# A change to a kernel

A Trainium2 kernel in Tile. Each change is traced through the code before it is run; then its result is given, and at the end why.

## The inputs

From the reference program:

~~~python
D_MODEL = 1024
BATCH = 1
SEQ = 512
DEPTH = 1
ROPE_THETA = 500000.0
POS_OFFSET_MAX = 4096
MLA_HEADS = 8
MLA_NOPE = 64
MLA_ROPE = 32
MLA_V = 64
Q_LORA = 256
KV_LORA = 128
ATTN_QBLOCK = 128
MOBA_HEADS = 8
MOBA_HD = 64
MOBA_ROT = MOBA_HD // 4
MOBA_BLOCK = 256
MOBA_TOPK = 3
MOBA_QCHUNK = 128
MIX_WIDTH = MLA_HEADS * MLA_V + MOBA_HEADS * MOBA_HD
IN_COLS = Q_LORA + KV_LORA + MLA_ROPE + 3 * MOBA_HEADS * MOBA_HD
N_EXPERTS = 32
MOE_TOPK = 4
D_FF = 1024
SWIGLU_LIMIT = 7.0
SWIGLU_ALPHA = 1.702
MOE_BLOCK = 128
DN_ALPHA = (2.0 * DEPTH) ** 0.25
DN_BETA = (8.0 * DEPTH) ** -0.25
kernel_name = 'hymba_mla_moba_gptoss_deepnorm'
~~~

The reference program's inputs, by name, type and shape:

~~~text
x: float32 [1, 512, 1024]
positions: int32 [1, 512]
w_in: float32 [1, 1024, 1952]
q_a_norm: float32 [1, 256]
w_q_b: float32 [1, 256, 768]
kv_a_norm: float32 [1, 128]
w_kv_b: float32 [1, 128, 1024]
w_o: float32 [1, 1024, 1024]
ln1_g: float32 [1, 1024]
ln1_b: float32 [1, 1024]
w_router: float32 [1, 1024, 32]
b_router: float32 [1, 32]
w_gate: float32 [1, 32, 1024, 1024]
b_gate: float32 [1, 32, 1024]
w_up: float32 [1, 32, 1024, 1024]
b_up: float32 [1, 32, 1024]
w_down: float32 [1, 32, 1024, 1024]
b_down: float32 [1, 32, 1024]
ln2_g: float32 [1, 1024]
ln2_b: float32 [1, 1024]
~~~

## The kernel

This version passes the check below. Parts that the changes do not touch are left out, as marked.

~~~python
import math
from contextlib import ExitStack
import numpy as np
import concourse.bass as bass
import concourse.tile as tile
from concourse import mybir
from concourse._compat import with_exitstack
F32 = mybir.dt.float32
F32R = mybir.dt.float32r
BF16 = mybir.dt.bfloat16
I32 = mybir.dt.int32
AF = mybir.ActivationFunctionType
ALU = mybir.AluOpType
AX = mybir.AxisListType
PSUM = bass.MemoryType.PSUM
DRAM = bass.MemoryType.DRAM
P = 128
T = 512
NT = T // P
D = 1024
KD = D // P
E = 32
FF = 1024
DN_ALPHA = 2.0 ** 0.25
NLARGE = 16
NFIX = 1
NEG = -1.0e30
NBMAX = 64
RANK_OF_STEP = [0, 1]
# ... lines 30 to 32 left out
LARGE = [r < NLARGE for r in RANK_OF_STEP]
_C = {}
def _const_array():
    cols = []
    def put(name, a):
        a = np.asarray(a, np.float32)
        off = sum(c.shape[1] for c in cols)
        _C[name] = (off, a.shape[1])
        cols.append(a)
    p = np.arange(P)
    put("ident", np.eye(P))
    put("iota", np.tile(np.arange(T)[None, :], (P, 1)))
    ia = (500000.0 ** (-np.arange(0, 32, 2) / 32.0)).astype(np.float32)
    ib = (500000.0 ** (-np.arange(0, 16, 2) / 16.0)).astype(np.float32)
    put("invrow", np.tile(np.concatenate([ia, ib])[None, :], (P, 1)))
# ... lines 48 to 55 left out
    put("keyrow", np.tile(key[None, :], (P, 1)))
# ... lines 57 to 64 left out
    put("seqrow", np.tile(seq[None, :], (P, 1)))
    put("iodup", np.tile(np.concatenate([np.arange(64)] * 2 + [np.arange(64, 96)] * 4)[None, :], (P, 1)))
    put("j64", np.tile((64.0 * np.arange(8))[None, :], (P, 1)))
    return np.ascontiguousarray(np.concatenate(cols, 1))
CONST = _const_array()
def _const_bf16():
    import ml_dtypes
    p = np.arange(P)
    a = np.concatenate([np.eye(P), np.where(p[None, :] <= p[:, None], 0.0, NEG), p[:, None] < p[None, :],
                        np.ones((P, P))], 1)
    return np.ascontiguousarray(a.astype(ml_dtypes.bfloat16))
CONSTB = _const_bf16()
@with_exitstack
def kernel_body(ctx: ExitStack, tc: tile.TileContext, a: dict, out: bass.AP, dbg=None):
    nc = tc.nc
    dbg = dbg or {}
    V, S, G, PE = nc.vector, nc.scalar, nc.gpsimd, nc.tensor
    cp = ctx.enter_context(tc.tile_pool(name="cp", bufs=1))
    ring = ctx.enter_context(tc.tile_pool(name="ring", bufs=8))
    dr = ctx.enter_context(tc.tile_pool(name="dr", bufs=1, space=DRAM))
    def rtile(name, dt=F32):
        return ring.tile([P, 4096], dt, tag="ring", name=name)
    NW = CONST.shape[1]
    x1d = dr.tile([T, D], F32, name="x1d")
    hxh, hxl = rtile("hxh", F32R), rtile("hxl", F32R)
    hq, hk, hwk, hwv, hat, hpt = (rtile(n) for n in ("hq", "hk", "hwk", "hwv", "hat", "hpt"))
    def k8(ap):
        return ap.rearrange("p (k t) -> p k t", k=KD)
# ... lines 93 to 101 left out
    cst = cp.tile([P, NW], F32, name="cst")
    def C(name):
        o, n = _C[name]
        return cst[:, o:o + n]
    post = cp.tile([P, NT], I32, name="post")
    gT = cp.tile([P, 3], F32, name="gT")
    cstb = cp.tile([P, 4, P], BF16, name="cstb")
    identb, cmaskb, ustrb, onesb = (cstb[:, i, :] for i in range(4))
    epst = cp.tile([P, 3], F32, name="epst")
    dumm = epst[:, 2:3]
    tokc = cp.tile([P, NT, 2], BF16, name="tokc")
# ... lines 113 to 127 left out
    ident = C("ident")
    V.memset(epst[:, 0:1], 1e-6)
    V.memset(epst[:, 1:2], 1e-5)
    pp = ctx.enter_context(tc.tile_pool(name="pp", bufs=8, space=PSUM))
    def bank(name):
        return pp.tile([P, 512], F32, tag="b", name=name)
    pE = tc.alloc_tile_pool(name="pE", bufs=1, side="right")
    qkT = pE.tile([P, 8, T], F32, name="qkT")
    vmo = pE.tile([P, NT, 512], F32, name="vmo")
    pB = tc.alloc_tile_pool(name="pB", bufs=1)
    def wsplit(src, n, name):
        h = pB.tile([P, 512], F32R, tag="wh", name="h" + name, bufs=3)
        l = pB.tile([P, 512], F32R, tag="wl", name="l" + name, bufs=3)
        S.copy(h[:, 0:n], src)
        V.tensor_tensor(l[:, 0:n], src, h[:, 0:n].bitcast(F32), ALU.subtract)
        return h, l
    def proj_k(ps, k, h, l, n, ts_=range(NT)):
        for t in ts_:
            o = ps[t][:, 0:n]
            tt = slice(t * P, (t + 1) * P)
            PE.matmul(o, xh[:, k, tt], h[:, 0:n], start=(k == 0), stop=False)
            PE.matmul(o, xh[:, k, tt], l[:, 0:n], start=False, stop=False)
            PE.matmul(o, xl[:, k, tt], h[:, 0:n], start=False, stop=(k == KD - 1))
    INV2PI = 1.0 / (2.0 * math.pi)
    MAGIC = 12582912.0
# ... lines 153 to 155 left out
        for dst, sh, off in ((sn, 0.0, 0.0), (cn, 0.25, math.pi / 2)):
# ... lines 157 to 167 left out
    cs = pB.tile([P, 2, NT, 24], F32, name="cs")
    posf = pB.tile([P, NT], F32, name="posf")
    ang = pB.tile([P, NT, 24], F32, name="ang")
    nb0 = pB.tile([P, NT, 24], F32, name="nb0")
    sins = []
    def trig():
        V.tensor_copy(posf, post)
        V.tensor_tensor(ang, posf.unsqueeze(2).to_broadcast([P, NT, 24]),
                        C("invrow").unsqueeze(1).to_broadcast([P, NT, 24]), ALU.mult)
        yield from sincos(ang, nb0, cs[:, 1], cs[:, 0])
        V.tensor_scalar(angT, posb_i, C("invT"), None, ALU.mult)
        yield from sincos(angT, nbT, sinT, cosT)
    angT = hk[:, 512:1024]
    nbT = hk[:, 1024:1536]
    sinT = pB.tile([P, T], F32, name="sinT")
    cosT = pB.tile([P, T], F32, name="cosT")
# ... lines 184 to 194 left out
    class Proj:
        def __init__(self):
            self.pend = []
            self.spl = {}
            self.left = 3 * KD * 2
            self.steps = self.gen()
        def adv(self, n=1):
            for _ in range(n):
                next(self.steps, None)
        def split(self, g):
            if g >= 3 * KD or g in self.spl:
                return
            if g == 2 * KD:
                assert prep_done[0]
                nc.sync.dma_start(wV, a["wB"][2])
            w = (wQ, wK, wV)[g // KD]
            self.spl[g] = wsplit(w[:, g % KD, :], 512, f"s{g}")
# ... lines 212 to 234 left out
        def evac(self, ci, t, ps):
# ... lines 236 to 238 left out
            tok = pB.tile([P, 512], F32, tag="tok", name=f"tok{ci}_{t}", bufs=4)
            S.activation(tok, ps, AF.Copy, scale=0.125 if ci == 0 else 1.0)
            tv = tok.rearrange("p (h d) -> p h d", h=8)
            u = pB.tile([P, 8, 2, 8], F32, tag="ropu", name=f"ru{ci}_{t}")
            w_ = pB.tile([P, 8, 2, 8], F32, tag="ropw", name=f"rw{ci}_{t}")
# ... lines 244 to 251 left out
            def tr():
                pt = bank(f"ptok{ci}_{t}")
                for j in range(4):
                    PE.transpose(pt[:, j * P:(j + 1) * P], tok[:, j * P:(j + 1) * P], ident)
                V.tensor_copy(qkT[:, ci * 4:ci * 4 + 4, t * P:(t + 1) * P],
                              pt.rearrange("p (j q) -> p j q", j=4))
            self.pend.append(tr)
    pj = Proj()
    lat = pB.tile([P, NT, 416], F32, name="lat")
    latT = pB.tile([P, 3, T], F32, name="latT")
    junk = pB.tile([P, 256], BF16, name="junk")
    ss = pB.tile([P, 2, NT], F32, name="ss")
    kro = pB.tile([P, NT, 4, 32], F32, name="kro")
    krt = pB.tile([P, 4, NT, 16], F32, name="krt")
    SC_A = 1.0 / math.sqrt(96.0)
# ... lines 267 to 270 left out
    for dst in sins:
# ... lines 272 to 334 left out
    class Unit:
        count = 0
        def __init__(self, pr, i, pool):
            self.pr, self.i, self.pool = pr, i, pool
            self.n = (i + 1) * P
            self.un = Unit.count
            Unit.count += 1
            self.tg = f"{pr}_{i}"
        def scores(self):
# ... lines 344 to 357 left out
            nmrs = pool.tile([P, 4], F32, tag="nm", name="nm" + tg, bufs=3)
            self.nm, self.rs = nmrs[:, 0:2], nmrs[:, 2:4]
            self.pb = pb0 if self.un % 2 else pool.tile([P, 2, T], F32, tag="pb", name="pb" + tg)
# ... lines 361 to 365 left out
        def norm(self):
            n = self.n
            V.reciprocal(self.rs, self.rs)
            for s in range(2):
                V.tensor_scalar(self.pb[:, s, :n], self.pb[:, s, :n], self.rs[:, s:s + 1], None, ALU.mult)
        def trans(self):
            n, i = self.n, self.i
            self.PT = PTb[self.un % 2]
            for s in range(2):
                pt = bank(f"pt{self.tg}_{s}")
                for j in range(i + 1):
                    PE.transpose(pt[:, j * P:(j + 1) * P], self.pb[:, s, j * P:(j + 1) * P], ident)
                if s == 0:
                    V.tensor_copy(self.PT[:, s, 0:n], pt[:, 0:n])
                else:
                    S.copy(self.PT[:, s, 0:n], pt[:, 0:n])
        def av(self):
            pr, i = self.pr, self.i
            pv = bank("av" + self.tg)
            v, hh = (vml, pr) if pr < 4 else (vmo, pr - 4)
            for j in range(i + 1):
                for s in range(2):
                    c0 = (2 * hh + s) * 64
                    PE.matmul(pv[64 * s:64 * s + 64, 0:P], v[:, j, c0:c0 + 64],
                              self.PT[:, s, j * P:(j + 1) * P], start=(j == 0), stop=(j == i))
            S.copy(attnT[:, pr, i * P:(i + 1) * P], pv[:, 0:P])
            if pr >= 4:
                moba_av[i] += 1
    pipe = [None, None]
    def run_units(units, fill, flush=False):
        for u in units + ([None, None] if flush else []):
            p1, p2_ = pipe
# ... lines 398 to 421 left out
        last = t == NT - 1
# ... lines 423 to 433 left out
    def mix_to(n):
        while mix_pos[0] < n and mix_step():
            pass
    def bfill(u, w):
        if u.pr >= 4 or u.i == 3:
            pj.adv(100)
            while pj.pend:
                pj.pend.pop(0)()
            if u.pr >= 4 and w:
                mix_to(min(3, u.pr - 3))
        else:
            pj.adv(1)
    run_units([Unit(pr, i, pB) for pr, i in seqB], bfill)
    pB.release()
    accp = ctx.enter_context(tc.tile_pool(name="accp", bufs=1))
    acc = accp.tile([P, NT, D], F32, name="acc")
    RT = accp.tile([P, NT, 5, E], BF16, name="RT")
    PG = accp.tile([P, NT, 2 * E], F32, name="PG")
    TTr = accp.tile([P, T], F32R, name="TT")
    TT = TTr.bitcast(F32)
    psel = accp.tile([96, E], BF16, name="psel")
    ordi = accp.tile([1, E], I32, name="ordi")
    nbi = accp.tile([1, 1], I32, name="nbi")
    cnt = accp.tile([P, E + 1], F32, name="cnt")
    rank = accp.tile([P, 1], F32, name="rank")
    capc = accp.tile([P, 1], F32, name="capc")
    nbc = accp.tile([P, 1], F32, name="nbc")
    b3 = accp.tile([96, 2, FF], BF16, name="b3")
    br = accp.tile([P, E], F32, name="br")
    maskd = accp.tile([P, NT, 4, E], BF16, name="maskd")
    pg = accp.tile([P, NT, 4, E], F32, name="pg")
    p2 = tc.alloc_tile_pool(name="p2", bufs=1)
    lng = p2.tile([P, 2, D], F32, name="lng")
    wr = p2.tile([P, KD, E], F32, name="wr")
# ... lines 468 to 471 left out
    def load_acc(t):
        nc.sync.dma_start(acc[:, t, :], a["x"][t * P:(t + 1) * P, :])
# ... lines 474 to 479 left out
    def wload(src, e, name, nchunk=1):
        sv = src[e].rearrange("o (p k) f -> p (o k f)", p=P)
        ts = []
        for h in range(2):
            w = rtile(f"{name}{h}")
            n = 4096 // nchunk
            for c in range(nchunk):
                nc.sync.dma_start(w[:, n * c:n * c + n], sv[:, 4096 * h + n * c:4096 * h + n * c + n])
            ts.append(w.rearrange("p (k f) -> p k f", k=4))
        return ts
    e0 = bass.ds(0, 1)
    early = [wload(a["w_gate"], e0, "wg0"), wload(a["w_up"], e0, "wu0")]
    def bias_prep(i):
        bs = bst[i]
        S.copy(b3[:, i], bs)
        V.tensor_tensor(bs[32:64], bs[32:64], b3[32:64, i], ALU.subtract)
        V.tensor_tensor(bs[64:96], bs[64:96], b3[64:96, i], ALU.subtract)
        yield
        S.copy(b3[32:64, i], bs[32:64])
        S.copy(b3[64:96, i], bs[64:96])
        yield
        V.tensor_tensor(bs[64:96], bs[64:96], b3[64:96, i], ALU.subtract)
        S.copy(b3[64:96, i], bs[64:96])
        yield
    def layer_norm(z, dst, gb, t, pool):
        st = pool.tile([P, 2, 6], F32, tag="lnst", name=f"lnst{t}", bufs=2)
        mv = pool.tile([P, 2], F32, tag="lnmv", name=f"lnmv{t}", bufs=2)
        nb = pool.tile([P, 1], F32, tag="lnnb", name=f"lnnb{t}", bufs=2)
# ... lines 508 to 521 left out
    iota = C("iota")
    def gen_ln(t):
        while t not in mix_done:
            yield
        z = acc[:, t, :]
        x1 = p2.tile([P, D], F32, tag="x1", name=f"x1_{t}")
# ... lines 528 to 531 left out
        x1T = p2.tile([P, KD, P], F32, tag="x1T", name=f"x1T{t}")
# ... lines 533 to 545 left out
        ls = p2.tile([P, P], F32, tag="ls", name=f"ls{t}")
        V.tensor_copy(ls, pl[:, 0:P])
        S.activation(z, x1, AF.Copy, scale=DN_ALPHA)
# ... lines 549 to 551 left out
        lg = p2.tile([P, E], F32, tag="lg", name=f"lg{t}")
# ... lines 553 to 556 left out
        mx = p2.tile([P, 8], F32, tag="mx8", name=f"mx8{t}")
        mi = p2.tile([P, 8], mybir.dt.uint32, tag="mi8", name=f"mi8{t}")
        tv = p2.tile([P, 4], F32, tag="tv", name=f"tv{t}")
        tsn = p2.tile([P, 2], F32, tag="ts", name=f"ts{t}")
        ts, nv0 = tsn[:, 0:1], tsn[:, 1:2]
        mif = p2.tile([P, 4], F32, tag="mif", name=f"mif{t}")
        eq = p2.tile([P, 4, E], F32, tag="eq", name=f"eq{t}")
# ... lines 564 to 586 left out
    def chain(*gs):
        for g in gs:
            yield from g
    lnq = chain(gen_ln(0), gen_ln(1), gen_ln(2), gen_ln(3))
    bq = chain(bias_prep(0), bias_prep(1))
    def cfill(u, w):
# ... lines 593 to 607 left out
        if u.i == 3 and q >= 4:
            next(lnq, None)
    run_units([Unit(pr, i, p2) for i in range(1, NT) for pr in range(4, 8)], cfill, True)
    S.activation(dumm, epst[:, 0:1], AF.Sqrt)
    if "attnT" in dbg:
        nc.sync.dma_start(dbg["attnT"], attnT)
    mix_to(KD * NT)
    early.append(wload(a["w_down"], e0, "wd0"))
    tk = C("tokid")
    G.tensor_copy(tokc[:, :, 0], tk[:, 0:NT])
    G.tensor_copy(tokc[:, :, 1], tk[:, NT:])
    G.tensor_copy(RT[:, :, 0, :], tk[:, 0:NT].unsqueeze(2).to_broadcast([P, NT, E]))
    G.tensor_copy(RT[:, :, 1, :], tk[:, NT:].unsqueeze(2).to_broadcast([P, NT, E]))
    for _ in lnq:
        pass
    p2.release()
    pE.release()
    p3 = ctx.enter_context(tc.tile_pool(name="p3", bufs=1))
    def ps_gu(name):
        return bank(name)
    def ps_tr(name):
        return bank(name).rearrange("p (a b) -> p a b", a=4)
    def ps_cb(name):
        return [bank(f"{name}c{c}") for c in range(2)]
    bd3 = p3.tile([96, D], F32R, name="bd3")
    Y = [p3.tile([P, 2, 512], F32R, name=f"Y{i}") for i in range(2)]
    Z = [p3.tile([P, 4, 256], F32R, name=f"Z{i}") for i in range(2)]
    ip = p3.tile([P, 2], F32, name="ip")
    iz = p3.tile([P, 4], F32, name="iz")
    Yo = [z_.rearrange("p a b -> p (a b)").rearrange("p (a b) -> p a b", a=2) for z_ in Z]
    ipo = iz[:, 0:2]
    def bdown_load():
        bds = []
        for h, tag in enumerate(("g512", "sg")):
            b = p3.tile([P, 512], F32, tag=tag, name=f"bds{h}")[0:96]
            for r in range(3):
                nc.sync.dma_start(b[32 * r:32 * r + 32], a["b_down"][:, 512 * h:512 * h + 512])
            bds.append(b)
        return bds
    def bdown_prep(bds):
        for h in range(2):
            hs = slice(512 * h, 512 * h + 512)
            S.copy(bd3[:, hs], bds[h])
            V.tensor_tensor(bd3[32:64, hs], bds[h][32:64], bd3[32:64, hs].bitcast(F32), ALU.subtract)
    def route_oh(n, posc, large):
        No = 256 if large else 128
        oh = p3.tile([P, NT, 256], BF16, tag="oh", name=f"oh{n}")
        V.tensor_tensor(oh[:, :, 0:No], C("iodup")[:, 0:No].unsqueeze(1).to_broadcast([P, NT, No]),
                        posc.to_broadcast([P, NT, No]), ALU.is_equal)
        return oh
    def route_tiles(n):
        xs = p3.tile([P, 2, 8], F32, tag="xs", name=f"xs{n}", bufs=3)
        ix = p3.tile([P, 2], F32, tag="ix", name=f"ix{n}", bufs=4)
        gt = p3.tile([P, 2], F32, tag="gt", name=f"gt{n}", bufs=4)
        ii = p3.tile([96, 1], I32, tag="ii", name=f"ii{n}", bufs=3)
        return xs, ix, gt, ii
    def route_mm(px, oh, rhs_t, large, n):
        for c in range(2 if large else 1):
            for t in range(NT):
                PE.matmul(px[:, 8 * c:8 * c + n], oh[:, t, 128 * c:128 * c + 128], rhs_t(t),
                          start=(t == 0), stop=(t == NT - 1))
    def gather(n, ii, ix, large):
        Cn = 96 if large else 64
        V.tensor_copy(ii[0:64], ix[0:64, 0:1])
        if large:
            V.tensor_copy(ii[64:96], ix[64:96, 1:2])
        xg = p3.tile([96, D], F32, tag="xg", name=f"xg{n}")
        G.indirect_dma_start(out=xg[0:Cn], out_offset=None, in_=x1d,
                             in_offset=bass.IndirectOffsetOnAxis(ap=ii[0:Cn], axis=0))
        return xg
    def route(n, oh, rhs_t, large):
        px = ps_tr(f"px{n}").rearrange("p a b -> p (a b)")
        route_mm(px, oh, rhs_t, large, 5)
        nx = 2 if large else 1
        xs, ix, gt, ii = route_tiles(n)
        V.tensor_copy(xs[:, 0:nx, 0:5], px[:, 0:16].rearrange("p (a b) -> p a b", a=2)[:, 0:nx, 0:5])
        V.tensor_tensor(ix[:, 0:nx], xs[:, 0:nx, 0], xs[:, 0:nx, 1], ALU.add)
        V.tensor_reduce(gt[:, 0:nx], xs[:, 0:nx, 2:5], AX.X, ALU.add)
        return gather(n, ii, ix, large), ix, gt
    def load_x(n, xg, large):
        Cn = 96 if large else 64
        xgT = p3.tile([P, KD, 96], F32, tag="xgT", name=f"xgT{n}", bufs=2)
        xv = xg.rearrange("n (p k) -> n k p", k=KD)
        for h in range(2):
            pt = ps_tr(f"pxg{n}{h}")
            for j in range(4):
                PE.transpose(pt[:, j, 0:Cn], xv[0:Cn, 4 * h + j, :], ident[0:Cn, 0:Cn])
            S.copy(xgT[:, 4 * h:4 * h + 4, 0:Cn], pt[:, :, 0:Cn])
        return xgT
    def mat64(ps, xt, w, sel, brow, rot=0, ks=range(KD)):
        for k in ks:
            for c in range(2):
                hf = c ^ rot
                PE.matmul(ps[64 * c:64 * c + 64, :], xt[:, k, 0:64], w[k // 4][:, k % 4, hf * 512:(hf + 1) * 512],
                          start=(k == 0), stop=(k == KD - 1 and brow is None))
        if brow is not None and ks[-1] == KD - 1:
            for c in range(2):
                PE.matmul(ps[64 * c:64 * c + 64, :], sel.to_broadcast([96, 64]), brow[:, c * 512:(c + 1) * 512],
                          start=False, stop=True)
    def mat32(o, xt, w, sel, brow, ks=range(KD)):
        for k in ks:
            for c in range(4):
                PE.matmul(o[32 * c:32 * c + 32, :], xt[:, k, 64:96], w[k // 4][:, k % 4, c * 256:(c + 1) * 256],
                          start=(k == 0), stop=False)
        if ks[-1] == KD - 1:
            for c in range(4):
                PE.matmul(o[32 * c:32 * c + 32, :], sel.to_broadcast([96, 32]), brow[:, c * 256:(c + 1) * 256],
                          start=False, stop=True)
    def matd32(ps, ht, wd, lam):
        for k in range(KD):
            for c in range(4):
                q = (c - lam) % 4
                PE.matmul(ps[32 * c:32 * c + 32, 0:256], ht[:, k, :], wd[k // 4][:, k % 4, q * 256:(q + 1) * 256],
                          start=(k == 0), stop=(k == KD - 1))
    def swi_g1(n, pgt, N):
        g = p3.tile([P, N], F32, tag=f"g{N}", name=f"g{n}")
        sg = p3.tile([P, 512], F32, tag="sg", name=f"sg{n}")[:, 0:N]
        V.tensor_scalar(g, pgt, 7.0, None, ALU.min)
        S.activation(sg, g, AF.Sigmoid, scale=1.702)
        return g, sg
    def swi_g2(g, sg):
        V.tensor_tensor(g, g, sg, ALU.mult)
    def swi_u(n, g, pup, N):
        u = p3.tile([P, 512], F32, tag="sg", name=f"u{n}") if N == 512 else \
            p3.tile([P, N], F32, tag=f"u{N}", name=f"u{n}")
        V.tensor_scalar(u, pup, 7.0, -7.0, ALU.min, ALU.max)
        V.scalar_tensor_tensor(u, u, 1.0, g, ALU.add, ALU.mult)
        return u
    class Combine:
        def __init__(self, pair, grp, t, first):
            self.pair, self.grp, self.t, self.first = pair, grp, t, first
        def prep(self):
            ts_ = slice(self.t * P, (self.t + 1) * P)
            self.ohp = p3.tile([P, 2, P], F32R, tag="ohp", name=f"ohp{self.pair}_{self.t}")
            for c in range(2):
                V.tensor_scalar(self.ohp[:, c, :], iota[:, ts_], ip[:, c:c + 1], None, ALU.is_equal)
            if self.grp is not None:
                self.ohz = p3.tile([P, 4, P], F32R, tag="ohz", name=f"ohz{self.pair}_{self.t}")
                for q in range(4):
                    V.tensor_scalar(self.ohz[:, q, :], iota[:, ts_], iz[:, q:q + 1], None, ALU.is_equal)
        def mm(self):
            ts_ = slice(self.t * P, (self.t + 1) * P)
            self.cb = cb = ps_cb(f"cb{self.pair}_{self.t}")
            if self.first:
                for c in range(2):
                    PE.matmul(cb[c], TTr[0:96, ts_], bd3[:, c * 512:(c + 1) * 512], start=True, stop=False)
            for c in range(2):
                for pi in range(2):
                    PE.matmul(cb[c], self.ohp[:, c, :], Y[pi][:, c, :],
                              start=(not self.first and pi == 0), stop=(self.grp is None and pi == 1))
            if self.grp is not None:
                for q in range(4):
                    for pi in range(2):
                        PE.matmul(cb[q // 2][:, (q % 2) * 256:(q % 2 + 1) * 256], self.ohz[:, q, :],
                                  Z[pi][:, q, :], start=False, stop=(pi == 1 and q % 2 == 1))
        def add(self):
            for c in range(2):
                av = acc[:, self.t, c * 512:(c + 1) * 512]
                V.tensor_tensor(av, av, self.cb[c], ALU.add)
    def combine_single(n, t):
        cb = ps_cb(f"cs{n}_{t}")
        ts_ = slice(t * P, (t + 1) * P)
        ohp = p3.tile([P, 2, P], F32R, tag="ohp", name=f"ohs{n}_{t}", bufs=1)
        for c in range(2):
            V.tensor_scalar(ohp[:, c, :], iota[:, ts_], ipo[:, c:c + 1], None, ALU.is_equal)
        for c in range(2):
            r = slice(64 * c, 64 * c + 64)
            for pi in range(2):
                PE.matmul(cb[c], ohp[r, c, :], Yo[pi][r, c, :], start=(pi == 0), stop=(pi == 1))
        for c in range(2):
            av = acc[:, t, c * 512:(c + 1) * 512]
            V.tensor_tensor(av, av, cb[c], ALU.add)
    def emit_y(pd, ix, gt, par, Yt, ipt):
        for c in range(2):
            r = slice(64 * c, 64 * c + 64)
            hf = c ^ par
            S.activation(Yt[0][r, hf, :], pd[r], AF.Copy, scale=gt[r, 0:1])
            V.scalar_tensor_tensor(Yt[1][r, hf, :], pd[r], gt[r, 0:1], Yt[0][r, hf, :].bitcast(F32),
                                   ALU.mult, ALU.subtract)
            V.tensor_copy(ipt[r, hf:hf + 1], ix[r, 0:1])
    def transpose_h(n, h):
        hT = p3.tile([P, KD, 64], F32, tag="hT", name=f"hT{n}")
        pt = ps_tr(f"pht{n}")
        for j in range(4):
            PE.transpose(pt[:, j, :], h[:, j * P:(j + 1) * P], ident)
        S.copy(hT.rearrange("p (c j) n -> p c j n", c=2), pt.rearrange("p j (c n) -> p c j n", c=2))
        return hT
    nop2 = lambda: None
    def step_small(n, par, xt, sel, wg, wu, wd, ix, gt, cbs, pre=nop2, mid=nop2):
        if cbs:
            cbs[0].prep()
        pre()
        pg_ = ps_gu(f"pg{n}")
        mat64(pg_, xt, wg, sel, b3[:, 0, :])
        g, sg = swi_g1(n, pg_, 512)
        mid()
        if cbs:
            cbs[0].mm()
            cbs[1].prep()
            cbs[0].add()
            cbs[1].mm()
        swi_g2(g, sg)
        if cbs:
            cbs[2].prep()
            cbs[1].add()
        pu_ = ps_gu(f"pu{n}")
        mat64(pu_, xt, wu, sel, b3[:, 1, :])
        h = swi_u(n, g, pu_, 512)
        if cbs:
            cbs[2].mm()
            cbs[3].prep()
        hT = transpose_h(n, h)
        if cbs:
            cbs[2].add()
            cbs[3].mm()
            cbs[3].add()
        pd = ps_gu(f"pd{n}")
        mat64(pd, hT, wd, None, None, par)
        emit_y(pd, ix, gt, par, Y, ip)
    def step_large(n, par, lam, xt, sel, wg, wu, wd, ix, gt, pre, mid, mid2):
        pre()
        pg_ = ps_gu(f"pg{n}")
        pgz = ps_gu(f"pgz{n}")
        mat64(pg_, xt, wg, sel, b3[:, 0, :], ks=range(0, 4))
        mat32(pgz[:, 0:256], xt, wg, sel, b3[:, 0, :], range(0, 4))
        mat64(pg_, xt, wg, sel, b3[:, 0, :], ks=range(4, KD))
        g, sg = swi_g1(n, pg_, 512)
        mat32(pgz[:, 0:256], xt, wg, sel, b3[:, 0, :], range(4, KD))
        swi_g2(g, sg)
        mid()
        gz, sgz = swi_g1(f"z{n}", pgz[:, 0:256], 256)
        pu_ = ps_gu(f"pu{n}")
        mat64(pu_, xt, wu, sel, b3[:, 1, :])
        swi_g2(gz, sgz)
        h = swi_u(n, g, pu_, 512)
        puz = ps_gu(f"puz{n}")
        mat32(puz[:, 0:256], xt, wu, sel, b3[:, 1, :], range(0, 4))
        hT = transpose_h(n, h)
        mat32(puz[:, 0:256], xt, wu, sel, b3[:, 1, :], range(4, KD))
        mid2()
        h32 = swi_u(f"z{n}", gz, puz[:, 0:256], 256)
        pd = ps_gu(f"pd{n}")
        mat64(pd, hT, wd, None, None, par, range(0, 5))
        hT3 = p3.tile([P, KD, 32], F32, tag="hT3", name=f"hT3{n}")
        pt = ps_tr(f"pht3{n}")
        for j in range(2):
            PE.transpose(pt[:, j, :], h32[:, j * P:(j + 1) * P], ident)
        S.copy(hT3.rearrange("p (q j) n -> p q j n", j=2),
               pt[:, 0:2, :].rearrange("p j (q n) -> p q j n", n=32))
        mat64(pd, hT, wd, None, None, par, range(5, KD))
        emit_y(pd, ix, gt, par, Y, ip)
        pd2 = ps_gu(f"pd2{n}")
        matd32(pd2, hT3, wd, lam)
        for c in range(4):
            r = slice(32 * c, 32 * c + 32)
            q = (c - lam) % 4
            S.activation(Z[0][r, q, :], pd2[r, 0:256], AF.Copy, scale=gt[r, 1:2])
            V.scalar_tensor_tensor(Z[1][r, q, :], pd2[r, 0:256], gt[r, 1:2], Z[0][r, q, :].bitcast(F32),
                                   ALU.mult, ALU.subtract)
            V.tensor_copy(iz[r, q:q + 1], ix[r, 1:2])
    def ov_mat(ps, xt, src, es, sel, brow):
        sv = src[es].rearrange("o (p k) f -> p (o k f)", p=P)
        w = [outb.rearrange("p (k f) -> p k f", k=4)] * 2
        for h in range(2):
            nc.sync.dma_start(outb, sv[:, 4096 * h:4096 * h + 4096])
            mat64(ps, xt, w, sel, brow, ks=range(4 * h, 4 * h + 4))
    def overflow(nv):
        tbd = dr.tile([NBMAX, P, 10], F32, name="tbd")
        ob = tailbuf[:, 2048:4096]
        tb = ob[:, 0:NBMAX * 10].rearrange("p (b f) -> p b f", f=10)
        ind = ob[:, 1024:1024 + NBMAX]
        t2 = ob[:, 1152:1152 + NBMAX]
        cum = ob[:, 1280:1281]
        cue = ob[:, 1281:1282]
        nb_ = ob[0:32, 1284:1285]
        us = ob[0:32, 1408:1536].rearrange("p (a e) -> p a e", a=4)
        on = ob[0:32, 1700:1700 + P]
        bi = iota[:, 0:NBMAX]
        V.memset(on, 1.0)
        V.memset(tb, 0.0)
        V.tensor_copy(us, ustrb[0:32, 0:32].unsqueeze(1).to_broadcast([32, 4, 32]))
        px = ps_tr("ovc").rearrange("p a b -> p (a b)")
        PE.matmul(px[:, 0:1], us.rearrange("p a e -> p (a e)"), nbc[0:32], start=True, stop=True)
        V.tensor_copy(cum, px[:, 0:1])
        V.tensor_tensor(cue, cum, nbc, ALU.add)
# ... lines 893 to 895 left out
        V.tensor_copy(tb[0:96, :, 8], ind[0:96])
        V.tensor_scalar(t2, bi, cum, 64.0, ALU.subtract, ALU.mult)
        V.tensor_scalar(t2, t2, capc, None, ALU.add)
        V.tensor_tensor(t2, t2, ind, ALU.mult)
        ps = ps_tr("ovs").rearrange("p a b -> p (a b)")
        PE.matmul(ps[:, 0:NBMAX], on, t2[0:32], start=True, stop=True)
        st_ = ob[:, 1600:1600 + NBMAX]
        V.tensor_copy(st_, ps[:, 0:NBMAX])
        V.tensor_scalar(t2, ind, C("eid"), None, ALU.mult)
        pe_ = ps_tr("ove").rearrange("p a b -> p (a b)")
        PE.matmul(pe_[:, 0:NBMAX], on, t2[0:32], start=True, stop=True)
        V.tensor_copy(tb[:, :, 9], pe_[:, 0:NBMAX])
        for t in range(NT):
            pa = ps_gu(f"ova{t}")
            PE.matmul(pa[:, 0:NBMAX], TT[96:128, t * P:(t + 1) * P], ind[96:128], start=True, stop=True)
            V.tensor_tensor(tb[:, :, t], pa[:, 0:NBMAX], st_, ALU.subtract)
            for r in (0, 64):
                pb_ = ps_gu(f"ovb{t}{r}")
                PE.matmul(pb_[:, 0:NBMAX], TT[r:r + 32, t * P:(t + 1) * P], ind[r:r + 32], start=True, stop=True)
                if r == 0:
                    V.tensor_copy(tb[:, :, 4 + t], pb_[:, 0:NBMAX])
                else:
                    V.tensor_tensor(tb[:, :, 4 + t], tb[:, :, 4 + t], pb_[:, 0:NBMAX], ALU.add)
        nc.sync.dma_start(tbd.rearrange("b p f -> p b f"), tb)
        with tc.For_i(0, nv, 1) as i:
            row = p3.tile([P, 10], F32, name="ovrow")
            nc.sync.dma_start(row, tbd[bass.ds(i, 1)].rearrange("o p f -> p (o f)"))
            ei = p3.tile([1, 1], I32, name="ovei")
            V.tensor_copy(ei, row[0:1, 9:10])
            e = nc.sync.value_load(ei, min_val=0, max_val=E - 1)
            es = bass.ds(e, 1)
            sel = p3.tile([96, 1], BF16, name="ovsel")
            V.tensor_copy(sel, row[0:96, 8:9])
            rt = p3.tile([P, NT, 5], BF16, name="ovrt")
            gr_ = p3.tile([P, NT], F32, name="ovgr")
            V.tensor_copy(rt[:, :, 0], RT[:, :, 0, 0])
            V.tensor_copy(rt[:, :, 1], RT[:, :, 1, 0])
            V.tensor_copy(rt[:, :, 2], row[:, 4:8])
            V.tensor_tensor(gr_, row[:, 4:8], rt[:, :, 2], ALU.subtract)
            V.tensor_copy(rt[:, :, 3], gr_)
            V.tensor_tensor(gr_, gr_, rt[:, :, 3], ALU.subtract)
            V.tensor_copy(rt[:, :, 4], gr_)
            xg, ix, gt = route(100, route_oh(100, row[:, 0:NT].unsqueeze(2), False), lambda t: rt[:, t, :], False)
            xt = load_x(100, xg, False)
            pg_ = ps_gu("ovpg")
            ov_mat(pg_, xt, a["w_gate"], es, sel, b3[:, 0, :])
            g, sg = swi_g1(100, pg_, 512)
            swi_g2(g, sg)
            pu_ = ps_gu("ovpu")
            ov_mat(pu_, xt, a["w_up"], es, sel, b3[:, 1, :])
            hT = transpose_h(100, swi_u(100, g, pu_, 512))
            pd = ps_gu("ovpd")
            ov_mat(pd, hT, a["w_down"], es, None, None)
            emit_y(pd, ix, gt, 0, Yo, ipo)
            for t in range(NT):
                combine_single(100, t)
    def lstep(s):
        e = nc.sync.value_load(ordi[0:1, s:s + 1], min_val=0, max_val=E - 1)
        es = bass.ds(e, 1)
        return (wload(a["w_gate"], es, f"wg{s}"), wload(a["w_up"], es, f"wu{s}"),
                wload(a["w_down"], es, f"wd{s}", 2 if s == E - 1 else 1))
    def roh(s):
        return route_oh(s, PG[:, :, s:s + 1], LARGE[s])
    def rstep(s, oh):
        return route(s, oh, lambda t: RT[:, t, :, s], LARGE[s])
    lam_of, nl = {}, 0
    for s in range(E):
# ... lines 963 to 965 left out
    px0 = bank("px0")
    route_mm(px0, oh0, lambda t: tokc[:, t, :], True, 2)
    xs0, ix0, gt0, ii0 = route_tiles(0)
    V.tensor_reduce(ix0, px0[:, 0:16].rearrange("p (a b) -> p a b", a=2)[:, :, 0:2], AX.X, ALU.add)
    xg0 = gather(0, ii0, ix0, True)
    bds = bdown_load()
    scr = p3.tile([P, 256], F32, tag="u256", name="scr")
    scr_off = [0]
    def sct(n, rows=P):
        o = scr_off[0]
        scr_off[0] += n
        return scr[0:rows, o:o + n]
# ... lines 978 to 984 left out
    for t in range(NT):
        PE.transpose(ptt[:, t * P:(t + 1) * P], pg[:, t].rearrange("p a e -> p (a e)"), ident)
    V.tensor_copy(cnt, pc[:, 0:E + 1])
    krow = sct(E)
# ... lines 989 to 996 left out
    pcol = sct(E, E)
    V.tensor_scalar(pcol, C("seqrow")[0:E], rank[0:E], None, ALU.is_equal)
    po = bank("po")
    PE.matmul(po[0:1, 0:E], C("eid")[0:E, :], pcol, start=True, stop=True)
    V.tensor_scalar(psel, C("seqrow")[0:96], rank[0:96], None, ALU.is_equal)
    V.tensor_scalar(pbk, C("seqblk"), rank, None, ALU.is_equal)
    V.tensor_copy(ordi, po[0:1, 0:E])
    V.tensor_tensor(TTr[64:96], ptt[64:96], TT[64:96], ALU.subtract)
    xts = {0: load_x(0, xg0, True)}
    ppg = bank("ppg").rearrange("p (t c) -> p t c", t=NT)[:, :, 0:2 * E]
    for t in range(NT):
        PE.matmul(ppg[:, t, :], TT[:, t * P:(t + 1) * P], pbk, start=True, stop=True)
    V.tensor_copy(PG, ppg)
    gs = PG[:, :, E:2 * E]
    gr = p3.tile([P, NT, E], F32, tag="g256", name="gr")
    V.tensor_copy(RT[:, :, 2, :], gs)
    V.tensor_tensor(gr, gs, RT[:, :, 2, :], ALU.subtract)
    V.tensor_copy(RT[:, :, 3, :], gr)
    V.tensor_tensor(gr, gr, RT[:, :, 3, :], ALU.subtract)
    V.tensor_copy(RT[:, :, 4, :], gr)
    bdown_prep(bds)
    oh1 = roh(1)
    def late_prep():
        pxg = bank("pxg0")
        route_mm(pxg, oh0, lambda t: RT[:, t, 2:5, 0], True, 3)
        V.tensor_reduce(gt0, pxg[:, 0:16].rearrange("p (a b) -> p a b", a=2)[:, :, 0:3], AX.X, ALU.add)
        V.tensor_scalar(capc, rank, float(NLARGE), 32.0, ALU.is_lt, ALU.mult)
        V.tensor_scalar(capc, capc, 64.0, None, ALU.add)
        ov = sct(1)
        V.tensor_tensor(ov, cnt[:, E:E + 1], capc, ALU.subtract)
        nbj = sct(8)
        V.tensor_scalar(nbj, C("j64"), ov, None, ALU.is_lt)
        V.tensor_reduce(nbc, nbj, AX.X, ALU.add)
        nbb = sct(1, E).bitcast(BF16)[:, 0:1]
        V.tensor_copy(nbb, nbc[0:E])
        pn = bank("pn")
        PE.matmul(pn[0:1, 0:1], nbb, onesb[0:E, 0:1], start=True, stop=True)
        V.tensor_copy(nbi, pn[0:1, 0:1])
    routed = {0: (xg0, ix0, gt0)}
    weights = {0: early}
    queue = []
    grp_ready = []
    ohs = {}
    def tail_setup():
        nc.sync.dma_start(gb2[:, 0, :], a["ln2_g"].partition_broadcast(P))
        nc.sync.dma_start(gb2[:, 1, :], a["ln2_b"].partition_broadcast(P))
    for s in range(E):
        if s + 1 < E:
            weights[s + 1] = lstep(s + 1)
        if s == E - 1:
            tailbuf, outb = rtile("tailbuf"), rtile("outb")
            gb2 = tailbuf[:, 0:2048].rearrange("p (a d) -> p a d", a=2)
            tail_setup()
            nv = nc.values_load(nbi[0:1, 0:1], min_val=0, max_val=NBMAX)
            with tc.If(nv > 0):
                overflow(nv)
        wg, wu, wd = weights.pop(s)
        xg, ix, gt = routed.pop(s)
        def ld(s=s):
            if s + 1 < E:
                xts[s + 1] = load_x(s + 1, routed[s + 1][0], LARGE[s + 1])
            if s + 2 < E:
                routed[s + 2] = rstep(s + 2, ohs.pop(s + 2))
        def oh_(s=s):
            if s + 2 < E:
                ohs[s + 2] = roh(s + 2)
        lam = lam_of.get(s)
        args = (xts.pop(s), psel[:, s:s + 1], wg, wu, wd, ix, gt)
        if s == 0:
            def mid0():
                routed[1] = rstep(1, oh1)
                oh_()
                late_prep()
            step_large(s, 0, 0, *args, nop2, mid0, ld)
        elif lam is None:
            step_small(s, s % 2, *args, queue, oh_, ld)
            queue = []
        else:
            assert not queue
            step_large(s, s % 2, lam % 4, *args, oh_, ld, nop2)
        if lam is not None and (lam % 4 == 3 or lam == NLARGE - 1):
            grp_ready.append(lam // 4)
        if s % 2 == 1:
            g_ = grp_ready.pop(0) if grp_ready else None
            queue = [Combine(s // 2, g_, t, s == 1) for t in range(NT)]
        if "step" in dbg and s + 1 == dbg["step"]:
            break
    assert all(q_.grp is None for q_ in queue)
    pz = {}
    def acc_to_psum(t):
        pz[t] = ps_cb(f"cbz{t}")
        for c in range(2):
            PE.matmul(pz[t][c], ident, acc[:, t, c * 512:(c + 1) * 512], start=True, stop=False)
    def finish(t):
        q_ = queue[t]
        for c in range(2):
            for pi in range(2):
                PE.matmul(pz[t][c], q_.ohp[:, c, :], Y[pi][:, c, :], start=False, stop=(pi == 1))
    def ln2(t):
        z = pz[t]
        st = p3.tile([P, 2, 6], F32, tag="lnst", name=f"lnst2{t}", bufs=2)
        mv = p3.tile([P, 2], F32, tag="lnmv", name=f"lnmv2{t}", bufs=2)
        nb = p3.tile([P, 2], F32, tag="lnnb", name=f"lnnb2{t}", bufs=2)
        o = outb[:, t * D:(t + 1) * D]
        for h in range(2):
            V.bn_stats(st[:, h, :], z[h])
        V.bn_aggr(mv, st)
        S.activation(nb[:, 0:1], mv[:, 1:2], AF.Sqrt, scale=1.0, bias=epst[:, 1:2])
        V.reciprocal(nb[:, 0:1], nb[:, 0:1])
        V.tensor_scalar(nb[:, 1:2], mv[:, 0:1], nb[:, 0:1], -1.0, ALU.mult, ALU.mult)
        return z, nb, o
    def ln2_apply(t, z, nb, o):
        for h in range(2):
            hs = slice(512 * h, 512 * h + 512)
            S.activation(o[:, hs], z[h], AF.Identity, scale=nb[:, 0:1], bias=nb[:, 1:2])
            G.tensor_tensor(o[:, hs], o[:, hs], gb2[:, 0, hs], ALU.mult)
            V.tensor_tensor(o[:, hs], o[:, hs], gb2[:, 1, hs], ALU.add)
            nc.sync.dma_start(out[t * P:(t + 1) * P, hs], o[:, hs])
    if "step" in dbg:
        return
    S.activation(dumm, epst[:, 0:1], AF.Sqrt)
    queue[0].prep()
    acc_to_psum(0)
    acc_to_psum(1)
    prev = None
    for t in range(NT):
        finish(t)
        if t + 2 < NT:
            acc_to_psum(t + 2)
        if t + 1 < NT:
            queue[t + 1].prep()
        cur = (t,) + ln2(t)
        if prev is not None:
            ln2_apply(*prev)
        prev = cur
    ln2_apply(*prev)
def host_arrays(x, positions, w_in, q_a_norm, w_q_b, kv_a_norm, w_kv_b, w_o, ln1_g, ln1_b,
                w_router, b_router, w_gate, b_gate, w_up, b_up, w_down, b_down, ln2_g, ln2_b):
    f = np.ascontiguousarray
    x2 = np.asarray(x)[0]
    wi = np.asarray(w_in)[0].reshape(KD, P, 1952).transpose(1, 0, 2)
    wq = np.asarray(w_q_b)[0].reshape(2, P, 8, 96).transpose(1, 0, 2, 3)
    rope = wq[..., 64:]
    wqb = np.concatenate([wq[..., :64], rope, rope[..., 16:], rope[..., :16]], -1).reshape(P, 2, 1024)
    wkv = np.asarray(w_kv_b)[0].reshape(P, 8, 128)
    wkvb = np.concatenate([wkv[..., :64].reshape(P, 512), wkv[..., 64:].reshape(P, 512)], -1)
    pos = np.asarray(positions)[0]
    return {
        "x": f(x2),
        "xT": f(x2.T.reshape(KD, P, T).transpose(1, 0, 2)),
        "positions": f(pos[None, :]),
        "pos_tok": f(pos.reshape(NT, P).T),
        "consts": CONST,
        "constb": CONSTB.reshape(P, 4, P),
        "wA": f(wi[:, :, 0:416]),
        "wB": f(np.stack([wi[:, :, 416 + 512 * i:416 + 512 * (i + 1)] for i in range(3)])),
        "gT": f(np.concatenate([np.asarray(q_a_norm)[0].reshape(2, P).T, np.asarray(kv_a_norm)[0].reshape(1, P).T], 1)),
        "wqb": f(wqb),
        "wkvb": f(wkvb),
        "w_o": f(np.asarray(w_o)[0].reshape(KD, P, D).transpose(1, 0, 2).reshape(P, KD * D)),
        "ln1_g": f(np.asarray(ln1_g)), "ln1_b": f(np.asarray(ln1_b)),
        "ln2_g": f(np.asarray(ln2_g)), "ln2_b": f(np.asarray(ln2_b)),
        "w_router": f(np.asarray(w_router)[0].reshape(KD, P, E).transpose(1, 0, 2)),
        "b_router": f(np.asarray(b_router)),
        "w_gate": f(np.asarray(w_gate)[0]), "b_gate": f(np.asarray(b_gate)[0]),
        "w_up": f(np.asarray(w_up)[0]), "b_up": f(np.asarray(b_up)[0]),
        "w_down": f(np.asarray(w_down)[0].reshape(E, KD, P, D).transpose(0, 2, 1, 3).reshape(E, FF, D)),
        "b_down": f(np.asarray(b_down)[0]),
    }
def kernel(**inputs):
# ... lines 1167 to 1169 left out
    arrs = host_arrays(**{k: np.asarray(v) for k, v in inputs.items()})
    nc = _bacc.Bacc("TRN2", target_bir_lowering=False, num_devices=1)
    aps = {k: nc.dram_tensor(k, v.shape, mybir.dt.from_np(v.dtype), kind="ExternalInput").ap()
           for k, v in arrs.items()}
    o = nc.dram_tensor("out_0_dram", (T, D), F32, kind="ExternalOutput").ap()
# ... lines 1175 to 1179 left out
~~~

## The check

Each version is built for the chip and then run in the instruction-level simulator with its race detector on. The run must end, and the outputs must be finite and agree with the reference within bounds. A version can fail by a data race, a semaphore race, a deadlock, NaN or inf, wrong values, a read of memory that it has not written, or a refusal by the build. The simulator fills memory that was never written with NaN and refuses most reads of bytes that still belong to an earlier tile. Tile gives a tile its slot at its first write; tiles of one tag take their slots in the order in which the code first writes them, while other ready work may be reordered; a deadlock over slots is found when the kernel is built.

## Change 1, to the kernel above

~~~diff
--- before.py
+++ after.py
@@ -793,19 +793,19 @@
         S.copy(hT.rearrange("p (c j) n -> p c j n", c=2), pt.rearrange("p j (c n) -> p c j n", c=2))
         return hT
     nop2 = lambda: None
-    def step_small(n, par, xt, sel, wg, wu, wd, ix, gt, cbs, pre=nop2, mid=nop2):
+    def step_small(n, par, xt, sel, wg, wu, wd, ix, gt, cbs, pre=nop2, mid=nop2, last=False):
         if cbs:
             cbs[0].prep()
         pre()
         pg_ = ps_gu(f"pg{n}")
         mat64(pg_, xt, wg, sel, b3[:, 0, :])
         g, sg = swi_g1(n, pg_, 512)
-        mid()
         if cbs:
             cbs[0].mm()
             cbs[1].prep()
             cbs[0].add()
             cbs[1].mm()
+        mid()
         swi_g2(g, sg)
         if cbs:
             cbs[2].prep()
@@ -823,7 +823,14 @@
             cbs[3].add()
         pd = ps_gu(f"pd{n}")
         mat64(pd, hT, wd, None, None, par)
-        emit_y(pd, ix, gt, par, Y, ip)
+        if last:
+            Yl = p3.tile([P, 2, 512], F32, tag="xg", name="Yl")
+            emit_last(pd, ix, gt, par, Yl)
+            for c in range(2):
+                V.tensor_copy(ip[64 * c:64 * c + 64, c:c + 1], ix[64 * c:64 * c + 64, 0:1])
+            return Yl
+        else:
+            emit_y(pd, ix, gt, par, Y, ip)
     def step_large(n, par, lam, xt, sel, wg, wu, wd, ix, gt, pre, mid, mid2):
         pre()
         pg_ = ps_gu(f"pg{n}")
@@ -1032,6 +1039,103 @@
         pn = bank("pn")
         PE.matmul(pn[0:1, 0:1], nbb, onesb[0:E, 0:1], start=True, stop=True)
         V.tensor_copy(nbi, pn[0:1, 0:1])
+    def emit_last(pd, ix, gt, par, Yl):
+        for c in range(2):
+            r = slice(64 * c, 64 * c + 64)
+            hf = c ^ par
+            if c and par:
+                V.tensor_scalar(Yl[r, hf, :], pd[r], gt[r, 0:1], None, ALU.mult)
+            else:
+                S.activation(Yl[r, hf, :], pd[r], AF.Copy, scale=gt[r, 0:1])
+    def step_last(Yl, xt, sel, wg, wu, wd, ix, gt):
+        n = E - 1
+        ohl = [p3.tile([P, 2, P], F32, tag="ohp", name="ohl0")]
+        ohl += [ohl_[:, 2 * i:2 * i + 2, :] for ohl_ in
+                (p3.tile([P, 4, P], F32, tag="ohz", name="ohl1"),) for i in range(2)]
+        ohl.append(p3.tile([P, 2, P], F32, tag="u256", name="ohl3"))
+        for c in range(2):
+            r = slice(64 * c, 64 * c + 64)
+            V.tensor_copy(ip[r, 1 - c:2 - c], ix[r, 0:1])
+        pg_ = ps_gu(f"pg{n}")
+        mat64(pg_, xt, wg, sel, b3[:, 0, :])
+        g, sg = swi_g1(n, pg_, 512)
+        S.activation(dumm, epst[:, 0:1], AF.Sqrt)
+        for t in range(NT):
+            for c in range(2):
+                V.tensor_scalar(ohl[t][:, c, :], iota[:, t * P:(t + 1) * P], ip[:, c:c + 1], None, ALU.is_equal)
+        swi_g2(g, sg)
+        pu_ = ps_gu(f"pu{n}")
+        mat64(pu_, xt, wu, sel, b3[:, 1, :])
+        h = swi_u(n, g, pu_, 512)
+        pz = {}
+        def acc_to_psum(t):
+            pz[t] = ps_cb(f"cbz{t}")
+            for c in range(2):
+                PE.matmul(pz[t][c], ident, acc[:, t, c * 512:(c + 1) * 512], start=True, stop=False)
+        def finish(t):
+            for c in range(2):
+                PE.matmul(pz[t][c], ohl[t][:, c, :], Yl[:, c, :], start=False, stop=True)
+        acc_to_psum(0)
+        hT = transpose_h(n, h)
+        acc_to_psum(1)
+        acc_to_psum(2)
+        pd = ps_gu(f"pd{n}")
+        mat64(pd, hT, wd, None, None, 1)
+        emit_last(pd, ix, gt, 1, Yl)
+        mvs, post_ = {}, []
+        def stats(t):
+            st = p3.tile([P, 2, 6], F32, tag="lnst", name=f"lnst2{t}", bufs=2)
+            mv = p3.tile([P, 2], F32, tag="lnmv", name=f"lnmv2{t}", bufs=2)
+            nb = p3.tile([P, 2], F32, tag="lnnb", name=f"lnnb2{t}", bufs=2)
+            for hh in range(2):
+                V.bn_stats(st[:, hh, :], pz[t][hh])
+            V.bn_aggr(mv, st)
+            S.activation(nb[:, 0:1], mv[:, 1:2], AF.Sqrt, scale=1.0, bias=epst[:, 1:2])
+            mvs[t] = mv, nb
+        def apply(t):
+            mv, nb = mvs[t]
+            z = pz[t]
+            V.reciprocal(nb[:, 0:1], nb[:, 0:1])
+            if modes[t] != "AA":
+                V.scalar_tensor_tensor(nb[:, 1:2], mv[:, 0:1], -1.0, nb[:, 0:1], ALU.mult, ALU.mult)
+            for hh in range(2):
+                hs = slice(512 * hh, 512 * hh + 512)
+                o = outb[:, t * D + 512 * hh:t * D + 512 * hh + 512]
+                gg, bb = gb2[:, 0, hs], gb2[:, 1, hs]
+                ov = out[t * P:(t + 1) * P, hs]
+                if modes[t][hh] == "A":
+                    V.scalar_tensor_tensor(o, z[hh], mv[:, 0:1], gg, ALU.subtract, ALU.mult)
+                    V.scalar_tensor_tensor(o, o, nb[:, 0:1], bb, ALU.mult, ALU.add)
+                    nc.sync.dma_start(ov, o)
+                    continue
+                S.activation(o, z[hh], AF.Identity, scale=nb[:, 0:1], bias=nb[:, 1:2])
+                G.tensor_tensor(o, o, gg, ALU.mult)
+                if modes[t][hh] == "C":
+                    G.tensor_tensor(o, o, bb, ALU.add)
+                    nc.sync.dma_start(ov, o)
+                else:
+                    def add(o=o, bb=bb, ov=ov):
+                        V.tensor_tensor(o, o, bb, ALU.add)
+                        nc.sync.dma_start(ov, o)
+                    post_.append(add)
+        modes = ("CB", "CB", "AB", "AA")
+        finish(0)
+        finish(1)
+        acc_to_psum(3)
+        finish(2)
+        finish(3)
+        stats(0)
+        stats(1)
+        apply(0)
+        stats(2)
+        apply(1)
+        while post_:
+            post_.pop(0)()
+        stats(3)
+        apply(2)
+        while post_:
+            post_.pop(0)()
+        apply(3)
     routed = {0: (xg0, ix0, gt0)}
     weights = {0: early}
     queue = []
@@ -1068,8 +1172,10 @@
                 oh_()
                 late_prep()
             step_large(s, 0, 0, *args, nop2, mid0, ld)
+        elif s == E - 1:
+            step_last(Yl, *args)
         elif lam is None:
-            step_small(s, s % 2, *args, queue, oh_, ld)
+            Yl = step_small(s, s % 2, *args, queue, oh_, ld, s == E - 2)
             queue = []
         else:
             assert not queue
@@ -1081,55 +1187,8 @@
             queue = [Combine(s // 2, g_, t, s == 1) for t in range(NT)]
         if "step" in dbg and s + 1 == dbg["step"]:
             break
-    assert all(q_.grp is None for q_ in queue)
-    pz = {}
-    def acc_to_psum(t):
-        pz[t] = ps_cb(f"cbz{t}")
-        for c in range(2):
-            PE.matmul(pz[t][c], ident, acc[:, t, c * 512:(c + 1) * 512], start=True, stop=False)
-    def finish(t):
-        q_ = queue[t]
-        for c in range(2):
-            for pi in range(2):
-                PE.matmul(pz[t][c], q_.ohp[:, c, :], Y[pi][:, c, :], start=False, stop=(pi == 1))
-    def ln2(t):
-        z = pz[t]
-        st = p3.tile([P, 2, 6], F32, tag="lnst", name=f"lnst2{t}", bufs=2)
-        mv = p3.tile([P, 2], F32, tag="lnmv", name=f"lnmv2{t}", bufs=2)
-        nb = p3.tile([P, 2], F32, tag="lnnb", name=f"lnnb2{t}", bufs=2)
-        o = outb[:, t * D:(t + 1) * D]
-        for h in range(2):
-            V.bn_stats(st[:, h, :], z[h])
-        V.bn_aggr(mv, st)
-        S.activation(nb[:, 0:1], mv[:, 1:2], AF.Sqrt, scale=1.0, bias=epst[:, 1:2])
-        V.reciprocal(nb[:, 0:1], nb[:, 0:1])
-        V.tensor_scalar(nb[:, 1:2], mv[:, 0:1], nb[:, 0:1], -1.0, ALU.mult, ALU.mult)
-        return z, nb, o
-    def ln2_apply(t, z, nb, o):
-        for h in range(2):
-            hs = slice(512 * h, 512 * h + 512)
-            S.activation(o[:, hs], z[h], AF.Identity, scale=nb[:, 0:1], bias=nb[:, 1:2])
-            G.tensor_tensor(o[:, hs], o[:, hs], gb2[:, 0, hs], ALU.mult)
-            V.tensor_tensor(o[:, hs], o[:, hs], gb2[:, 1, hs], ALU.add)
-            nc.sync.dma_start(out[t * P:(t + 1) * P, hs], o[:, hs])
     if "step" in dbg:
         return
-    S.activation(dumm, epst[:, 0:1], AF.Sqrt)
-    queue[0].prep()
-    acc_to_psum(0)
-    acc_to_psum(1)
-    prev = None
-    for t in range(NT):
-        finish(t)
-        if t + 2 < NT:
-            acc_to_psum(t + 2)
-        if t + 1 < NT:
-            queue[t + 1].prep()
-        cur = (t,) + ln2(t)
-        if prev is not None:
-            ln2_apply(*prev)
-        prev = cur
-    ln2_apply(*prev)
 def host_arrays(x, positions, w_in, q_a_norm, w_q_b, kv_a_norm, w_kv_b, w_o, ln1_g, ln1_b,
                 w_router, b_router, w_gate, b_gate, w_up, b_up, w_down, b_down, ln2_g, ln2_b):
     f = np.ascontiguousarray
~~~

### Trace

1. Hunks in order.
 - `step_small` gains `last`. `mid()` moves from before `cbs[0].mm()` to after `cbs[1].mm()`. This touches tags xgT, xg, oh, xs, ix, gt, ii and the shared bank tag "b".
 - With `last`, the tail of `step_small` replaces `emit_y` by a tile `Yl` on tag "xg", `emit_last`, and copies into `ip`.
 - New `emit_last` reads `pd`, `gt` and writes `Yl`.
 - New `step_last` uses tags ohp, ohz, u256, g512, sg, hT, lnst, lnmv, lnnb, the bank tag "b", and `outb`, `gb2`, `acc`, `ip`.
 - In the main loop, s = 31 goes to `step_last`; each small step assigns `Yl`, and s = 30 passes True.
 - The old closing code after the loop goes.

2. Which steps reach the new code? `assert not queue` forbids a large step right after an odd one. The old code asserted that the last queue had no group, and took s = 31 as part of its closing pair. `RANK_OF_STEP` is partly left out, so the exact list is not seen; s = 30 follows odd s = 29 with a full queue, so it must be small. s = 31 goes to `step_last` by number.

3. The moved `mid()`. On a middle small step, say s = 10, the bank order is pg (1), cb0 (2), cb1 (2), then two pxg banks from `load_x`, and px from `rstep`: eight in all. Next, cb2 and pu need banks that `cbs[0].add()`, `swi_g1` and the copies release, none of which waits on a later bank. The xg tile of s+2 is written after `load_x(s+1)` has read the previous one. No circle appears here.

4. Names. `emit_last` is defined after `step_small` but before the loop calls it, as a closure of the enclosing kernel function. `outb` and `gb2` are assigned at the top of s = 31, before `step_last` runs. `Yl` is bound at s = 30. Lookup succeeds.

5. Contents of `Yl` and `ip`. At s = 30 par = 0: rows 0–63 go to half 0 and rows 64–127 to half 1, and `ip[64c.., c]` is written. At s = 31 par = 1: `hf = c ^ 1`, so the other two quarters are written, and `ip[r, 1 - c:2 - c]` fills the other two. Every byte is written before `finish` reads `Yl[:, c, :]`, and before `is_equal` reads `ip`. `cbs[3].prep()` reads the old `ip` earlier in step 30, and Tile tracks that. Values are sound.

6. Operand rules. `V.scalar_tensor_tensor(o, z[hh], mv[:, 0:1], gg, ...)` has one PSUM tensor input, which the Trainium skill's page on PSUM allows (a second would read as zeros). The GpSimd operations take `o`, `gg`, `bb`, all in SBUF. The tile sizes fit their tags: `Yl` is 4096 bytes like `xg`; ohl3 is 1024 bytes like `u256`; ohl0 and ohl1 match ohp and ohz. No space is added.

7. Banks in `step_last`. cbz0, cbz1 and cbz2 hold six; `pd` is the seventh. cbz3 needs two, obtained once `emit_last` releases `pd`. `emit_last` does not wait on cbz3, and nothing after it is required by `pd`. That closes.

8. Algebra of the closing norm. "AA" computes (z − mean)·g, then times rstd plus b; the others use scale rstd and bias −mean·rstd, with `nb[:, 1:2]` set for every mode but "AA". `post_` is drained after `apply(1)` and `apply(2)`. All eight half tiles are stored.

9. The slot of `Yl`. Tag "xg" is allocated by `gather`: `xg = p3.tile([96, D], F32, tag="xg", ...)` with no `bufs`, and `p3` has `bufs=1`. So there is one slot. Trip s = 30: `ld` calls `load_x(31, ...)`, the last reader of xg31, and then s + 2 = 32 skips `rstep`. `Yl` takes the slot at its first write, in `emit_last` at the end of step 30. Its last accessors are the `finish` matmuls in step 31. Does anything allocate "xg" between them?

10. Trip s = 31, before `step_last`: `with tc.If(nv > 0): overflow(nv)`. It is traced whatever `nv` turns out to be. Its loop body prints `xg, ix, gt = route(100, ...)`, and `route` ends in `return gather(n, ii, ix, large), ix, gt`. So xg100, tag "xg", is first written by `G.indirect_dma_start` there. In written order it comes after `Yl`, and the only slot belongs to `Yl`.

11. Can `Yl` be released before the overflow block? Its release needs all accessors: the writes of `emit_last(pd, ix, gt, 1, Yl)` in step 31 and `finish(0..3)`. `finish(t)` accumulates on `pz[t]`, started by `acc_to_psum(t)`, which reads `acc[:, t, ...]`. Overflow writes that same `acc` in `combine_single(100, t)`: `V.tensor_tensor(av, av, cb[c], ALU.add)`. So `finish` must follow the overflow's add, which follows the matmuls, which follow `load_x(100, xg, ...)`, which follows the write of xg100, which needs the slot of `Yl`. That is a circle.

12. Could reordering or the conditional break it? An If block is scheduled as one unit, so the release of `Yl` cannot be slipped into it, and the true dependence through `acc` forbids hoisting `finish`. In the version before, xg31 was fully read at s = 30, so the slot was free at this point. The left-out lines of `overflow` are about the counts ahead of the loop and do not touch the printed `route` call.

13. Only "xg" is affected.

14. Weighing. Values, bank use and operand legality trace clean. The one certain fault is the single "xg" slot held by `Yl` across the overflow block; it is independent of data, since the block is always emitted. Forecast: the build stops on a slot deadlock before anything runs.

Verdict before the run: it deadlocks (chance of passing: 4 in 100).

### Result

The version deadlocked.

~~~text
DeadlockException: Deadlock detected!
Tile xg100_9689 (needed by I-9578, BassTileConditionalBlock from kernel.py::1155) is waiting for a slot of tag 'xg' of pool 'p3' (bufs=1); all of that tag's slots are held by Yl_9555.
If the tiles on a line above must be live at the same time, raise bufs= for their tag or give some of them another tag.
  line 1234, in kernel: with _tile.TileContext(nc) as tc:
~~~

## Trying a fix

Steps 9 to 11 found this fault: xg100_9689, wanted by the overflow block, waits on the one slot held by Yl_9555. A repair must keep Yl outside tag "xg" without adding space. Y[0] is 4096 bytes, last read in step 30, and overflow writes Z instead, so its slot serves.

~~~diff
--- before.py
+++ after.py
@@ -631,5 +631,5 @@
         return [bank(f"{name}c{c}") for c in range(2)]
     bd3 = p3.tile([96, D], F32R, name="bd3")
-    Y = [p3.tile([P, 2, 512], F32R, name=f"Y{i}") for i in range(2)]
+    Y = [p3.tile([P, 2, 512], F32R, tag=f"Y{i}", name=f"Y{i}") for i in range(2)]
     Z = [p3.tile([P, 4, 256], F32R, name=f"Z{i}") for i in range(2)]
     ip = p3.tile([P, 2], F32, name="ip")
@@ -825,5 +825,5 @@
         mat64(pd, hT, wd, None, None, par)
         if last:
-            Yl = p3.tile([P, 2, 512], F32, tag="xg", name="Yl")
+            Yl = p3.tile([P, 2, 512], F32, tag="Y0", name="Yl")
             emit_last(pd, ix, gt, par, Yl)
             for c in range(2):
~~~

The last readers of Y[0] are the combine matmuls of step 30, ahead of the first write of Yl, so its slot comes free without waiting on overflow. Overflow then finds "xg" free once xg31 is read. Yl has the same size, so the space total stays. The remaining risk is a second fault in the closing code, such as a race, that the failed build hid; bank counts and the lnst, lnmv and lnnb slots trace clean. Chance of passing: 84 in 100.

The patched version passed the check.

The run confirms that `Yl` can take the slot of `Y[0]`; neither hunk was tested alone, and the patched version was not run on a chip. It cures the fault and keeps the whole change: `emit_y` used to overwrite `Y` at the same point of step 30. "A repair must keep Yl outside tag "xg"" is too strong: xg100 could have taken tag "Y0" instead. Nor is "without adding space" part of the rule: a second slot of "xg", as the message offers, would also break the circle, at 4096 more bytes per partition; whether they fit is not shown. Neither was run.

## Why change 1 failed

The deciding rule, from the code and the message, is that a tag has `bufs` slots, and while all of them are held a new tile of that tag waits until every accessor of one holder is done. Before the change, `load_x(31, ...)` at s = 30 was the last reader on tag "xg" ahead of the overflow block, so the slot was free when that block came.

On a chip. The build stops while the instructions are being ordered, so no program exists and nothing reaches a chip.

The trace in hindsight. The forecast was right, decided by steps 9 to 11.

Step 8 is false in part: "the others use scale rstd and bias −mean·rstd". `modes[2]` is "AB", so the first half of tile 2 takes the `modes[t][hh] == "A"` path and uses no such bias; five of the eight halves use that scale and bias. It changes nothing in the outcome.

Step 2 leans on the partly omitted `RANK_OF_STEP`, and step 12 on omitted lines of `overflow`, both openly. The first result settles the slot question alone, since the build stopped there. The patched version then passed, which bears out the values and banks of the closing code with `Yl` in the slot of `Y[0]`.

To carry over. When a tile is given an existing tag, list each allocation of that tag written between its first write and its last access, conditional blocks included, and compare with `bufs`. Then check whether any remaining access of the holder has to wait for work that needs the new tile, here the overflow block through `acc`.
